# A change to a kernel

A Trainium2 kernel in Tile. Each change is traced through the code before it is run; then its result is given, and at the end why.

## The inputs

From the reference program:

~~~python
D_MODEL = 1024
BATCH = 1
SEQ = 256
DEPTH = 2
HEAD_DIM = 64
ROPE_DIM = HEAD_DIM // 4
ROPE_THETA = 500000.0
Q_BLOCK = 128
LN_EPS = 1e-5
DIFF_HEADS = 4
NSA_HEADS = 8
NSA_KV_HEADS = 2
NSA_CMP_LEN = 32
NSA_CMP_STRIDE = 16
NSA_CMP_HIDDEN = 256
NSA_SEL_LEN = 64
NSA_TOPK = 8
NSA_WINDOW = 512
NSA_Q_BLOCK = 64
NSA_N_BRANCH = 3
NSA_BIG = 1e4
NEG = -1e30
FOX_HEADS = D_MODEL // HEAD_DIM
FOX_WIDTH = FOX_HEADS * HEAD_DIM
D_FF = 4 * D_MODEL
ALPHA = (2 * DEPTH) ** 0.25
BETA = (8 * DEPTH) ** -0.25
N_EVEN = (DEPTH + 1) // 2
N_ODD = DEPTH // 2
DIFF_QK = DIFF_HEADS * 2 * HEAD_DIM
DIFF_V = DIFF_HEADS * 2 * HEAD_DIM
NSA_Q = NSA_HEADS * HEAD_DIM
NSA_KV = NSA_KV_HEADS * HEAD_DIM
EVEN_SPLITS = (DIFF_QK, DIFF_QK, DIFF_V, NSA_Q, NSA_KV, NSA_KV, NSA_KV, NSA_KV, NSA_KV, NSA_KV, NSA_HEADS * NSA_N_BRANCH)
EVEN_COLS = sum(EVEN_SPLITS)
EVEN_MIX = DIFF_V + NSA_Q
ODD_SPLITS = (FOX_WIDTH, FOX_WIDTH, FOX_WIDTH, FOX_HEADS)
ODD_COLS = sum(ODD_SPLITS)
DEPTH_2 = 1
def setup_inputs(seed=0):
    out = dict(first_inputs(seed))
    for name, value in second_inputs(seed + 1).items():
        if name != "x":
            out[name + "_2"] = value
    return out
def setup_inputs(seed=0):
    import zlib
    import numpy as np
    out = dict(_drawn_inputs(seed))
    spreads = {}
    factors = {'diff_subln': 3.785,
     'nsa_pe': 3.171,
     'nsa_cmp_b1': 5.353,
     'norm1_g_2': 2.817,
     'attn_sink_2': 64.0}
    for name, (base, spread) in spreads.items():
        noise = np.random.default_rng([zlib.crc32(name.encode()), seed]).standard_normal(out[name].shape)
        drawn = base * np.exp(spread * noise) if base else spread * noise
        out[name] = __import__('jax').numpy.asarray(drawn.astype(out[name].dtype))
    for name, factor in factors.items():
        out[name] = (out[name] * factor).astype(out[name].dtype)
    return out
~~~

## The kernel

This version passes the check below. Parts that the changes do not touch are left out, as marked.

~~~python
import math
from contextlib import ExitStack
import numpy as np
import concourse.bass as bass
import concourse.tile as tile
from concourse import mybir
from concourse._compat import with_exitstack
F32 = mybir.dt.float32
F32R = mybir.dt.float32r
BF16 = mybir.dt.bfloat16
I32 = mybir.dt.int32
AF = mybir.ActivationFunctionType
ALU = mybir.AluOpType
AX = mybir.AxisListType
P = 128
S = 256
D = 1024
ALPHA = 4.0 ** 0.25
NEG = -1e30
NE = 64
def constants():
    c = {}
# ... lines 23 to 33 left out
    col = np.tile(np.arange(64), 4).astype(np.float32)
# ... lines 35 to 47 left out
    U = (np.arange(S)[:, None] <= np.arange(S)[None]).astype(np.float32)
# ... lines 49 to 63 left out
def tile_net(ctx: ExitStack, tc: tile.TileContext, a, out, dbg=None):
    nc = tc.nc
    te, ve, se, ge, sy = nc.tensor, nc.vector, nc.scalar, nc.gpsimd, nc.sync
    x_in = a["x"][0]
    def dump(name, ap):
        if dbg and name in dbg:
            sy.dma_start(dbg[name], ap)
    def bc(ap, *shape):
        return ap.to_broadcast(list(shape))
    cp = ctx.enter_context(tc.tile_pool(name="cp", bufs=1))
    PSUM = bass.MemoryType.PSUM
    pmm = ctx.enter_context(tc.tile_pool(name="pmm", bufs=2, space=PSUM))
    ptp = ctx.enter_context(tc.tile_pool(name="ptp", bufs=2, space=PSUM))
    sm = ctx.enter_context(tc.tile_pool(name="sm", bufs=4))
    xp = ctx.enter_context(tc.tile_pool(name="xp", bufs=2))
    cur = {}
    def ps(tag):
        pool = {"mm": pmm, "tp": ptp}.get(tag) or cur[tag]
        return pool.tile([P, 512], F32, tag=tag, name="ps_" + tag)
    class psum_phase:
        def __init__(self, **tags):
            self.tags = tags
        def __enter__(self):
            self.es = ExitStack()
            cur.clear()
            for t, n in self.tags.items():
                cur[t] = self.es.enter_context(tc.tile_pool(name="p" + t, bufs=n, space=PSUM))
        def __exit__(self, *e):
            self.es.close()
    ident = cp.tile([P, P], F32, name="ident")
    ge.memset(ident, 0.0)
    ge.affine_select(out=ident, in_=ident, compare_op=ALU.not_equal, fill=1.0, base=0,
                     pattern=[[-1, P]], channel_multiplier=1)
    identb = cp.tile([P, P], BF16, name="identb")
    ve.tensor_copy(identb, ident)
    eps5 = cp.tile([P, 2], F32, name="eps5")
    ve.memset(eps5[:, 0:1], 1e-5)
    ve.memset(eps5[:, 1:2], 1e-6)
    x = xp.tile([P, 2, D], F32, tag="x", name="x0")
    for tb in range(2):
        sy.dma_start(x[:, tb], x_in[tb * P:(tb + 1) * P, :])
    def const(name, shape, src=None):
        t = cp.tile(shape, F32, name="c_" + name)
        sy.dma_start(t, a[name] if src is None else src)
        return t
# ... lines 109 to 113 left out
    maskb = cp.tile([P, 2, P], BF16, name="maskb")
    ve.tensor_copy(maskb, masks)
    dense = ctx.enter_context(ExitStack())
    xtp = dense.enter_context(tc.tile_pool(name="xtp", bufs=1))
    raw = dense.enter_context(tc.tile_pool(name="raw", bufs=5))
    hlp = dense.enter_context(tc.tile_pool(name="hlp", bufs=4))
    def load(src, k, n):
        t = raw.tile([P, k, n], F32, tag="raw", name="raw")
        sy.dma_start(t, src)
        return t
    def split(v, k, n):
        h = hlp.tile([P, k, n], F32R, tag="wh", name="wh")
        l = hlp.tile([P, k, n], F32R, tag="wl", name="wl")
        se.activation(h, v, AF.Copy)
        ve.tensor_tensor(l, v, h.bitcast(F32), op=ALU.subtract)
        return h, l
    def mm3(o, xh, xl, wh, wl, start, stop):
        te.matmul(o, xh, wh, start=start, stop=False, skip_group_check=True)
        te.matmul(o, xl, wh, start=False, stop=False, skip_group_check=True)
        te.matmul(o, xh, wl, start=False, stop=stop, skip_group_check=True)
# ... lines 134 to 146 left out
    def split_T(xx, xh, xl):
        for tb in range(2):
            for q in range(2):
                b = ps("tp")
                for j in range(4):
                    te.transpose(b[:, j * P:(j + 1) * P], xx[:, tb, (4 * q + j) * P:(4 * q + j + 1) * P], ident)
                hv = xh[:, 4 * q:4 * q + 4, tb * P:(tb + 1) * P]
                bv = b.rearrange("p (j t) -> p j t", j=4)
                se.activation(hv, bv, AF.Copy)
                ve.tensor_tensor(xl[:, 4 * q:4 * q + 4, tb * P:(tb + 1) * P], bv, hv.bitcast(F32), op=ALU.subtract)
    def xT_tiles():
        xh = xtp.tile([P, 8, S], F32R, tag="xh", name="xh")
        xl = xtp.tile([P, 8, S], F32R, tag="xl", name="xl")
        return xh, xl
    lns = ctx.enter_context(ExitStack())
    lnp = lns.enter_context(tc.tile_pool(name="lnp", bufs=1))
    def load_ln(layer, i):
        g = lnp.tile([P, D], F32, tag="lng", name="lng")
        b = lnp.tile([P, D], F32, tag="lnb", name="lnb")
        sy.dma_start(g, bc(a["ln_gain"][layer, i:i + 1, :], P, D))
        sy.dma_start(b, bc(a["ln_bias"][layer, i:i + 1, :], P, D))
        return g, b
    def ln(acc, xx, gb):
        g, b = gb
        y = xp.tile([P, 2, D], F32, tag="x", name="xn")
        for tb in range(2):
            st = sm.tile([P, 2, 6], F32, tag="st", name="st")
# ... lines 174 to 177 left out
            mv = sm.tile([P, 4], F32, tag="mv", name="mv")
# ... lines 179 to 185 left out
    def mlp(xh, xl, wup, wdn, mp):
        acc = [[ps("acc") for _ in range(2)] for _ in range(2)]
        def up(c):
# ... lines 189 to 202 left out
            hh = mp.tile([P, 4, S], F32R, tag="hh", name="hh")
            hl = mp.tile([P, 4, S], F32R, tag="hl", name="hl")
            for i in range(2):
                rr = mp.tile([P, 512], F32, tag="rr", name="rr")
                sq = mp.tile([P, 512], F32, tag="sq", name="sq")
# ... lines 208 to 212 left out
            return hh, hl
        def down(c, hh, hl):
            for r in range(2):
                r0 = c * 512 + r * 256
                t = load(wdn[r0:r0 + 256, :].rearrange("(k p) f -> p k f", p=P), 2, D)
                for k in range(2):
                    fb = 2 * r + k
                    wh, wl = split(t[:, k, :].rearrange("p (a b) -> p a b", a=2), 2, 512)
                    for tb in range(2):
                        s = slice(tb * P, tb * P + P)
                        for hf in range(2):
                            mm3(acc[tb][hf], hh[:, fb, s], hl[:, fb, s], wh[:, hf, :], wl[:, hf, :],
                                c == 0 and fb == 0, c == 7 and fb == 3)
# ... lines 226 to 232 left out
        return acc
    def out_part(mh, ml, w, hf, r, pt, first, last):
        t = load(w[r * 512:(r + 1) * 512, hf * 512:(hf + 1) * 512].rearrange("(k p) f -> p k f", p=P), 4, 512)
        for h2 in range(2):
            wh, wl = split(t[:, 2 * h2:2 * h2 + 2, :], 2, 512)
            for k in range(2):
                kt = 4 * r + 2 * h2 + k
                for tb in range(2):
                    s = slice(tb * P, tb * P + P)
                    mm3(pt[tb], mh[:, kt, s], ml[:, kt, s], wh[:, k, :], wl[:, k, :],
                        first and h2 == 0 and k == 0, last and h2 == 1 and k == 1)
    def rope16(v, H, tb, ap):
        t = ap.tile([P, 8, 16], F32, tag="ropet", name="ropet")
        r = rope[:, tb]
        ge.tensor_tensor(t[:, :H, 0:8], v[:, :, 8:16], bc(r[:, None, 16:24], P, H, 8), op=ALU.mult)
        ge.tensor_tensor(t[:, :H, 8:16], v[:, :, 0:8], bc(r[:, None, 24:32], P, H, 8), op=ALU.mult)
        ge.tensor_tensor(v[:, :, 0:16], v[:, :, 0:16], bc(r[:, None, 0:16], P, H, 16), op=ALU.mult)
        ge.tensor_tensor(v[:, :, 0:16], v[:, :, 0:16], t[:, :H, :], op=ALU.add)
    def to_T(dst, src, n, tb, eng):
        b = ps("tp")
        for j in range(n):
            te.transpose(b[:, j * P:(j + 1) * P], src[:, j * P:(j + 1) * P], ident)
        bv = b[:, :n * P].rearrange("p (j t) -> p j t", j=n)
        o = dst[:, :, tb * P:(tb + 1) * P]
        if eng is se:
            se.copy(o, bv)
        else:
            ve.tensor_copy(o, bv)
    def scores(q, k0, k1, ap, extra=None):
        pt = ap.tile([P, 2, 384], F32, tag="pt", name="pt")
        l = sm.tile([P, 2, 2], F32, tag="l", name="l")
        m = sm.tile([P, 2, 4], F32, tag="m", name="m")
# ... lines 265 to 281 left out
    def p_T(pv, ap, eng):
        b = ps("tp")
        for j in range(3):
            te.transpose(b[:, j * P:(j + 1) * P], pv[:, j * P:(j + 1) * P], ident)
        t = ap.tile([P, 384], F32, tag="pT", name="pT")
        if eng is se:
            se.copy(t, b[:, :384])
        else:
            ve.tensor_copy(t, b[:, :384])
        return t
    def hl_evac(b, mh, ml):
        se.activation(mh, b, AF.Copy)
        ve.tensor_tensor(ml, b, mh.bitcast(F32), op=ALU.subtract)
    def pv_pair(b, pts, v, start):
        for tb in range(2):
            for h in range(2):
                o = b[h * 64:h * 64 + 64, tb * P:S]
                te.matmul(o, v(h, tb), pts[h][:, tb * S:tb * S + S - tb * P], start=start and tb == 0, stop=False,
                          skip_group_check=True)
    xh, xl = xT_tiles()
    split_T(x, xh, xl)
    W = a["w_in_even"][0]
    def mix_tiles(mixp):
        return (mixp.tile([P, 8, S], F32R, tag="mh", name="mh"), mixp.tile([P, 8, S], F32R, tag="ml", name="ml"))
    with ExitStack() as es:
        mh, ml = mix_tiles(es.enter_context(tc.tile_pool(name="mix0", bufs=1)))
        ap = es.enter_context(tc.tile_pool(name="at0", bufs=2))
        a1 = es.enter_context(tc.tile_pool(name="at0s", bufs=1))
        gb = load_ln(0, 0)
        pe_sb = a1.tile([32, P], F32, name="pe_sb")
        sy.dma_start(pe_sb, a["nsa_pe"][0].rearrange("j (a b) d -> (j a) (b d)", b=2))
        b1_sb = a1.tile([64, 256], F32, name="b1_sb")
        for j in range(2):
            sy.dma_start(b1_sb[32 * j:32 * j + 32, :], bc(a["nsa_cmp_b1"][0, j:j + 1, :], 32, 256))
        w2_sb = a1.tile([P, 2, 2, 64], F32, name="w2_sb")
        sy.dma_start(w2_sb, a["nsa_cmp_w2"][0].rearrange("j (k p) d -> p j k d", p=P))
        lp = a1.tile([P, 256], F32, name="lp")
        sy.dma_start(lp, bc(a["diff_lambda"][0:1].rearrange("o a b -> o (a b)"), P, 256))
        g08 = a1.tile([P, P], F32, name="g08")
        sy.dma_start(g08, bc(a["diff_subln"][0:1, :], P, P))
        ve.tensor_scalar(g08, g08, 0.8, None, op0=ALU.mult)
        lt = sm.tile([P, 2, 64], F32, tag="lt", name="lt", bufs=1)
        lpv = lp.rearrange("p (a b c) -> p a b c", a=2, b=2)
        ve.tensor_mul(lt, lpv[:, :, 0, :], lpv[:, :, 1, :])
        ls = sm.tile([P, 4], F32, tag="ls", name="ls", bufs=1)
# ... lines 327 to 330 left out
        peT = a1.tile([P, 2, 16], F32, name="peT")
# ... lines 332 to 340 left out
        for br in ("s", "w"):
            kT[br] = a1.tile([P, 2, S], F32, name="kT" + br)
            v_sb[br] = a1.tile([P, 2, P], F32, name="v" + br)
        def kv_branch(br, psrc, tb):
            kd = ap.tile([P, 2, 2, 64], F32, tag="kd", name="kd")
            ve.tensor_copy(kd, bc(psrc[:, 0:128].rearrange("p (g d) -> p g d", g=2)[:, :, None, :], P, 2, 2, 64))
            rope16(kd.rearrange("p g e d -> p (g e) d"), 4, tb, ap)
            se.copy(v_sb[br][:, tb, :], psrc[:, 128:256])
            to_T(kT[br], kd.rearrange("p g e d -> p (g e d)"), 2, tb, ve)
        CT = [a1.tile([P, 16, 2, 16], F32, name=f"CT{j}") for j in range(2)]
        ptc = [ps("s") for _ in range(2)]
        for tb in range(2):
            h = ap.tile([P, 4, 2, 64], F32, tag="hc", name="hc")
# ... lines 354 to 370 left out
        gate = a1.tile([P, 2, 24], F32, name="gate")
        for tb in range(2):
            kv_branch("w", c2[tb][:, 0:256], tb)
            se.activation(gate[:, tb], c2[tb][:, 256:280], AF.Exp, scale=-1.0)
        ve.tensor_scalar(gate, gate, 1.0, None, op0=ALU.add)
        ve.reciprocal(gate, gate)
        gv = gate.rearrange("p t (h b) -> p t h b", b=3)
        def qk_chunk(c0, scale, name):
            pt = proj(xh, xl, W, c0, 512)
            T = a1.tile([P, 4, S], F32, name=name)
            for tb in range(2):
                h = ap.tile([P, 8, 64], F32, tag="hq", name="hq")
                se.activation(h.rearrange("p h d -> p (h d)"), pt[tb], AF.Copy, scale=scale)
                rope16(h, 8, tb, ap)
                to_T(T, h.rearrange("p h d -> p (h d)"), 4, tb, ve)
            return T
# ... lines 387 to 394 left out
        hid = a1.tile([64, 256], F32, name="hid")
# ... lines 396 to 400 left out
        hidT = a1.tile([P, 2, 32], F32, name="hidT")
        hidR = a1.tile([P, 2, 2, 4, 16], F32, name="hidR")
        bv = b[:, :128].rearrange("p (k j m) -> p k j m", k=2, j=2)
# ... lines 404 to 413 left out
        vblk = a1.tile([P, 8, 64], F32, name="vblk")
        ve.tensor_tensor(vblk, bc(b2[:, None, 0:64], P, 8, 64), bc(blk[:, :, None], P, 8, 64), op=ALU.mult)
        kcs = a1.tile([32, 2, 64], F32, name="kcs")
        ve.tensor_copy(kcs, bc(b[:32, None, 0:64], 32, 2, 64))
        kct = a1.tile([32, 2, 16], F32, name="kct")
# ... lines 419 to 424 left out
        kcT = a1.tile([P, 32], F32, name="kcT")
        ve.tensor_copy(kcT, b[:, 0:32])
        pcT = a1.tile([P, S], F32, name="pcT")
        for tb in range(2):
# ... lines 429 to 433 left out
            sc = ap.tile([P, 8, 16], F32, tag="scm", name="scm")
            r = sm.tile([P, 2, 8], F32, tag="scr", name="scr")
# ... lines 436 to 448 left out
        def nsa_pair(p):
# ... lines 450 to 453 left out
            for bi, br in ((1, "s"), (2, "w")):
                pt, l = scores(qnT[:, p], kT[br][:, g], kT[br][:, g], ap)
                f = sm.tile([P, 2, 2], F32, tag="f", name="f")
# ... lines 457 to 465 left out
        def diff_head(h, ob, va):
            pt, l = scores(qaT[:, h], kaT[:, h], kaT[:, h], ap)
            f = sm.tile([P, 2, 2], F32, tag="f", name="f")
# ... lines 469 to 483 left out
        va = a1.tile([P, 2, 512], F32, name="va")
        for tb in range(2):
# ... lines 486 to 493 left out
        acc0 = [ps("mm"), ps("mm")]
        out_part(mh, ml, wo, 0, 1, acc0, True, False)
        for qb in range(2):
            sq = ap.tile([P, 512], F32, tag="osq", name="osq")
            se.activation(sq, ob[qb], AF.Square)
            r = sm.tile([P, 4], F32, tag="orr", name="orr")
# ... lines 500 to 502 left out
            on = ap.tile([P, 512], F32, tag="on", name="on")
# ... lines 504 to 512 left out
        if dbg and "mix0" in dbg:
            mt = a1.tile([P, 8, S], F32, name="mt")
            ve.tensor_add(mt, mh.bitcast(F32), ml.bitcast(F32))
            dump("mix0", mt)
        with psum_phase(acc=2):
            out_part(mh, ml, wo, 0, 0, acc0, False, True)
            acc1 = [ps("acc"), ps("acc")]
# ... lines 520 to 525 left out
    def mlp_layer(layer, x):
        gb = load_ln(layer, 1)
        xh, xl = xT_tiles()
        split_T(x, xh, xl)
        with tc.tile_pool(name="mp", bufs=2) as mp, psum_phase(acc=4):
            acc = mlp(xh, xl, a["mlp_w_up"][layer], a["mlp_w_down"][layer], mp)
            return ln(acc, x, gb)
    x = mlp_layer(0, x)
    dump("x2", x)
    if dbg and "stop2" in dbg:
        return
    bp = ctx.enter_context(tc.tile_pool(name="bp", bufs=1, side="right"))
    identr = bp.tile([P, P], F32R, name="identr")
    ve.tensor_copy(identr, ident)
    kTa = bp.tile([P, 2, 512], F32, name="kTa")
    vall = bp.tile([P, 4, P], F32, name="vall")
    nsink = bp.tile([P, 8], F32, name="nsink")
    sy.dma_start(nsink, bc(a["attn_sink_2"][0:1, :], P, 8))
    ve.tensor_scalar(nsink, nsink, -1.0, None, op0=ALU.mult)
    modrow = [bp.tile([P, 512], F32, name=f"mod{g}") for g in range(3)]
    sT = bp.tile([P, 8, 32], F32, name="sT")
    cs = bp.tile([16, 3, P], F32, name="cs")
# ... lines 548 to 557 left out
    def ada(g, wp):
        bt = wp.tile([P, 512], F32, tag="adab", name="adab")
# ... lines 560 to 564 left out
        for kt in range(8):
            t = wp.tile([P, 2048], F32, tag="adaw", name="adaw", bufs=2)
# ... lines 567 to 570 left out
        ve.tensor_tensor(modrow[g], b, bt, op=ALU.add)
    def mod_bcast(which, src, wp):
        g, i0 = which // 2, (which % 2) * 2
        h = wp.tile([P, 512], F32R, tag="mbh", name="mbh")
        l = wp.tile([P, 512], F32R, tag="mbl", name="mbl")
        se.activation(h, modrow[g], AF.Copy)
        ve.tensor_tensor(l, modrow[g], h.bitcast(F32), op=ALU.subtract)
        out = []
        for i in range(2):
            r = 32 * (i0 + i) + src
            e = bc(identr[:, r:r + 1], P, P)
            b = ps("tp")
            te.matmul(b, e, h, start=True, stop=False)
            te.matmul(b, e, l, start=False, stop=True)
            out.append(b)
        return out
    def mod_affine(isc, ish, src, gname, wp):
        A = wp.tile([P, D], F32, tag=f"A{src}", name="A")
        B = wp.tile([P, D], F32, tag=f"B{src}", name="B")
        sy.dma_start(A, bc(a[gname][0:1, :], P, D))
        for i, b in enumerate(mod_bcast(isc, src, wp)):
            s = slice(i * 512, (i + 1) * 512)
            ve.scalar_tensor_tensor(A[:, s], b, 1.0, A[:, s], op0=ALU.add, op1=ALU.mult)
        for i, b in enumerate(mod_bcast(ish, src, wp)):
            se.copy(B[:, i * 512:(i + 1) * 512], b)
        return A, B
    def rms_mod(xx, A, B, hx, wp):
        for tb in range(2):
            scr = wp.tile([P, D], F32, tag="rscr", name="rscr")
            r = sm.tile([P, 2], F32, tag="rms", name="rms")
            se.activation(scr, xx[:, tb], AF.Square, accum_out=r[:, 0:1])
            se.activation(r[:, 0:1], r[:, 0:1], AF.Sqrt, bias=eps5[:, 1:2], scale=1.0 / D)
            ve.reciprocal(r[:, 1:2], r[:, 0:1])
            ve.scalar_tensor_tensor(hx[:, tb], xx[:, tb], r[:, 1:2], A, op0=ALU.mult, op1=ALU.mult)
            ve.tensor_add(hx[:, tb], hx[:, tb], B)
    Wi = a["w_in_2"][0]
    def kv2(pt, slot, rope_fn, wp):
        for tb in range(2):
            kd = wp.tile([P, 2, 2, 64], F32, tag="kd", name="kd")
            ve.tensor_copy(kd, bc(pt[tb][:, 0:128].rearrange("p (g d) -> p g d", g=2)[:, :, None, :], P, 2, 2, 64))
            if rope_fn:
                rope_fn(kd.rearrange("p g e d -> p (g e) d"), 4, tb)
            se.copy(vall[:, 2 * slot + tb, :], pt[tb][:, 128:256])
            to_T(kTa[:, :, slot * S:(slot + 1) * S], kd.rearrange("p g e d -> p (g e d)"), 2, tb, ve)
    with tc.tile_pool(name="cx", bufs=1) as wp, psum_phase(acc=4):
        ada(0, wp)
        A, B = mod_affine(1, 0, 1, "norm1_g_2", wp)
        cx = wp.tile([P, 2, D], F32, name="cx")
        for tb in range(2):
# ... lines 620 to 626 left out
    W = a["w_in_odd"][0]
    with ExitStack() as es:
        mh, ml = mix_tiles(es.enter_context(tc.tile_pool(name="mix1", bufs=1)))
        ap = es.enter_context(tc.tile_pool(name="at1", bufs=2))
        a1 = es.enter_context(tc.tile_pool(name="at1s", bufs=1))
        gb = load_ln(1, 0)
        wf = a1.tile([P, 8, 16], F32, name="wf")
        sy.dma_start(wf, W[:, 3072:3088].rearrange("(k p) f -> p k f", p=P))
        wfh = a1.tile([P, 8, 16], F32R, name="wfh")
        wfl = a1.tile([P, 8, 16], F32R, name="wfl")
        se.activation(wfh, wf, AF.Copy)
        ve.tensor_tensor(wfl, wf, wfh.bitcast(F32), op=ALU.subtract)
        fb = a1.tile([P, 16], F32, name="fb")
        sy.dma_start(fb, bc(a["fox_f_bias"][0:1, :], P, 16))
        cum = a1.tile([P, 2, S], F32, name="cum")
# ... lines 642 to 650 left out
        z = a1.tile([P, 6, 32], F32, name="z")
# ... lines 652 to 666 left out
        for tb in range(2):
            te.matmul(cq[:16, :S], z[:, 5, tb * 16:tb * 16 + 16], cum[:, tb, :], start=tb == 0, stop=tb == 1)
        zero = a1.tile([P, S], F32, name="zero")
        ge.memset(zero, 0.0)
        CK = a1.tile([P, S], F32R, name="CK")
# ... lines 672 to 674 left out
        E = a1.tile([P, 16], F32R, name="E")
        ve.tensor_tensor(E, ident[:, 0:16], ident[:, 32:48], op=ALU.add)
        va = a1.tile([P, 2, D], F32, name="fva")
        fqT = [a1.tile([P, 4, S], F32, name=f"fq{i}") for i in range(2)]
        fkT = [a1.tile([P, 4, S], F32, name=f"fk{i}") for i in range(2)]
        for half in range(2):
            for T, c0, sc_ in ((fqT, 0, 0.125), (fkT, 1024, 1.0)):
                pt = proj(xh, xl, W, c0 + half * 512, 512)
                for tb in range(2):
                    h = ap.tile([P, 512], F32, tag="hq", name="hq")
# ... lines 685 to 689 left out
            for p4 in range(4):
                p = half * 4 + p4
                def extra(b, h):
                    e = bc(E[:, 2 * p + h:2 * p + h + 1], P, P)
                    te.matmul(b[:, 0:P], e, CK[:, 0:P], start=False, stop=False, skip_group_check=True)
                    te.matmul(b[:, P:384], e, CK, start=False, stop=False, skip_group_check=True)
                pt, l = scores(fqT[half][:, p4], fkT[half][:, p4], fkT[half][:, p4], ap, extra)
                f = sm.tile([P, 2, 2], F32, tag="f", name="f")
# ... lines 698 to 707 left out
        acc0 = [ps("mm"), ps("mm")]
        out_part(mh, ml, wo, 0, 0, acc0, True, False)
        pa.__exit__()
        with psum_phase(acc=2):
            out_part(mh, ml, wo, 0, 1, acc0, False, True)
            acc1 = [ps("acc"), ps("acc")]
# ... lines 714 to 717 left out
    with tc.tile_pool(name="ad", bufs=1) as wp:
# ... lines 719 to 725 left out
    with tc.tile_pool(name="hx", bufs=1) as wp:
        A, B = mod_affine(1, 0, 0, "norm1_g_2", wp)
        hx = wp.tile([P, 2, D], F32, name="hx")
# ... lines 729 to 731 left out
    with ExitStack() as es:
        mh, ml = mix_tiles(es.enter_context(tc.tile_pool(name="mix2", bufs=1)))
        ap = es.enter_context(tc.tile_pool(name="at2", bufs=2))
        a1 = es.enter_context(tc.tile_pool(name="at2s", bufs=1))
        pa = psum_phase(s=3, o=1)
        pa.__enter__()
        ropex = a1.tile([P, 2, 64], F32, name="ropex")
        sy.dma_start(ropex, a["ropex"])
        band = a1.tile([P, 2, 4 * S], F32, name="band")
        sy.dma_start(band, a["band"])
        rcnt = a1.tile([P, 4, S], F32, name="rcnt")
        sy.dma_start(rcnt.rearrange("p g t -> p (g t)"), bc(a["rcnt"], P, 4 * S))
        pw = a1.tile([P, 4, P], F32, name="pw")
        sy.dma_start(pw, a["pool_w_2"][0].rearrange("g c d -> c g d"))
        psc = a1.tile([4, P], F32, name="psc")
        sy.dma_start(psc, a["pool_scale_2"][0].rearrange("(g p) -> g p", p=P))
        psT = a1.tile([P, 4], F32, name="psT")
# ... lines 749 to 751 left out
        def ropex_fn(v, H, tb):
# ... lines 753 to 757 left out
            t = ap.tile([P, 2, 8, 2, 16], F32, tag="rx", name="rx")
# ... lines 759 to 765 left out
        qT = a1.tile([P, 4, S], F32, name="qT")
        pt = proj(xh, xl, Wi, 0, 512)
        for tb in range(2):
            h = ap.tile([P, 8, 64], F32, tag="hq", name="hq")
# ... lines 770 to 772 left out
        for p in range(4):
            g = p // 2
            PT = [ap.tile([P, 4, S], F32, tag=f"PT{h}", name="PT") for h in range(2)]
            for qb in range(2):
                bs = [ps("s"), ps("s")]
                m = sm.tile([P, 2], F32, tag="m2", name="m2")
                l = sm.tile([P, 3, 2], F32, tag="l2", name="l2")
                pt = ap.tile([P, 2, 512], F32, tag="pt", name="pt")
# ... lines 781 to 812 left out
        psb = a1.tile([P, 2, 512], F32, name="psb")
        pt = proj(xh, xl, Wi, 768, 512)
        for tb in range(2):
            se.copy(psb[:, tb], pt[tb])
        for g in range(4):
# ... lines 818 to 820 left out
            d = ap.tile([P, S], F32, tag="pd", name="pd")
# ... lines 822 to 827 left out
        wo = a["w_out_2"][0]
        acc0 = [ps("mm"), ps("mm")]
        out_part(mh, ml, wo, 0, 1, acc0, True, False)
        pa.__exit__()
        with psum_phase(acc=2), tc.tile_pool(name="g1p", bufs=1) as gp:
            out_part(mh, ml, wo, 0, 0, acc0, False, True)
            acc1 = [ps("acc"), ps("acc")]
            out_part(mh, ml, wo, 1, 1, acc1, True, False)
            out_part(mh, ml, wo, 1, 0, acc1, False, True)
            G1 = gp.tile([P, D], F32, name="G1")
            for i, b in enumerate(mod_bcast(2, 0, gp)):
                se.copy(G1[:, i * 512:(i + 1) * 512], b)
            x5 = xp.tile([P, 2, D], F32, tag="x", name="x5")
            for tb in range(2):
                for hf in range(2):
                    s = slice(hf * 512, (hf + 1) * 512)
                    ve.tensor_tensor(x5[:, tb, s], (acc0, acc1)[hf][tb], G1[:, s], op=ALU.mult)
                    ve.tensor_add(x5[:, tb, s], x5[:, tb, s], x[:, tb, s])
        x = x5
    moe = ctx.enter_context(ExitStack())
    mo1 = moe.enter_context(tc.tile_pool(name="mo1", bufs=1, side="right"))
    xgh = mo1.tile([P, 2, 8, P], F32R, name="xgh")
    xgl = mo1.tile([P, 2, 8, P], F32R, name="xgl")
    Rr = mo1.tile([P, 2, S], F32R, name="Rr")
    posm = mo1.tile([P, 2, NE], F32, name="posm")
    cnt = mo1.tile([1, 32], I32, name="cnt")
    iota = mo1.tile([P, 4, NE], F32, name="iota")
    ge.iota(iota, pattern=[[NE, 4], [1, NE]], base=0, channel_multiplier=0, allow_small_or_imprecise_dtypes=True)
    G2 = mo1.tile([P, D], F32, name="G2")
    acc_p = moe.enter_context(tc.tile_pool(name="pacc", bufs=4, space=PSUM))
    acc = [[acc_p.tile([P, 512], F32, tag="acc", name="acc") for _ in range(2)] for _ in range(2)]
    with ExitStack() as es:
        a1 = es.enter_context(tc.tile_pool(name="rt", bufs=1))
        A, B = mod_affine(4, 3, 0, "norm2_g_2", a1)
        for i, b in enumerate(mod_bcast(5, 0, a1)):
            se.copy(G2[:, i * 512:(i + 1) * 512], b)
        hx = a1.tile([P, 2, D], F32, name="hx2")
# ... lines 865 to 868 left out
        for tb in range(2):
# ... lines 870 to 872 left out
        wr = a1.tile([P, 8, NE], F32, name="wr")
        sy.dma_start(wr, a["w_router_2"][0].rearrange("(k p) e -> p k e", p=P))
        rb = a1.tile([P, NE], F32, name="rb")
        sy.dma_start(rb, bc(a["router_bias_2"][0:1, :], P, NE))
        wrh = a1.tile([P, 8, NE], F32R, name="wrh")
        wrl = a1.tile([P, 8, NE], F32R, name="wrl")
        se.activation(wrh, wr, AF.Copy)
        ve.tensor_tensor(wrl, wr, wrh.bitcast(F32), op=ALU.subtract)
# ... lines 881 to 886 left out
        sc = a1.tile([P, 2, NE], F32, name="rsc")
        se.activation(sc, lg[:, 0:128].rearrange("p (t e) -> p t e", t=2), AF.Sigmoid)
        bi = a1.tile([P, 2, NE], F32, name="rbi")
        ve.tensor_tensor(bi, sc, bc(rb[:, None, :], P, 2, NE), op=ALU.add)
        bg = bi.rearrange("p t (g e) -> p (t g) e", e=8)
        m = a1.tile([P, 4, 16], F32, name="rm")
        eq = a1.tile([P, 16, 8], F32, name="req")
# ... lines 894 to 901 left out
        gs = a1.tile([P, 2, 16], F32, name="rgs")
# ... lines 903 to 905 left out
        v8 = a1.tile([P, 2, 8], F32, name="rv8")
        gr = a1.tile([P, 2, 16], F32, name="rgr")
        mask = a1.tile([P, 2, NE], F32, name="rmask")
        for tb in range(2):
# ... lines 910 to 915 left out
        for tb in range(2):
            ve.max(out=v8[:, tb], in_=bi[:, tb])
            ve.match_replace(out=mask[:, tb], in_to_replace=v8[:, tb], in_values=bi[:, tb], imm_value=1e30)
        ve.tensor_scalar(mask, mask, 1e30, None, op0=ALU.is_equal)
        gt = a1.tile([P, 2, NE], F32, name="rgt")
        rs = a1.tile([P, 2], F32, name="rrs")
        ve.tensor_tensor(gt, sc, mask, op=ALU.mult)
        ve.tensor_reduce(rs, gt, axis=AX.X, op=ALU.add)
        ve.reciprocal(rs, rs)
        for tb in range(2):
# ... lines 926 to 929 left out
        mkb = a1.tile([P, 2, NE], BF16, name="mkb")
        ve.tensor_copy(mkb, mask)
        tri = a1.tile([P, P], BF16, name="tri")
        ones = a1.tile([P, P], BF16, name="ones")
        ge.memset(ones, 1.0)
        ge.affine_select(out=tri, in_=ones, compare_op=ALU.is_gt, fill=0.0, base=0, pattern=[[1, P]],
                         channel_multiplier=-1)
# ... lines 937 to 943 left out
        ve.tensor_scalar(posm, posm, 1.0, None, op0=ALU.subtract)
        cf = a1.tile([1, 32], F32, name="cf")
        ve.tensor_reduce(cf, pq[:1, 128:192].rearrange("p (a b) -> p a b", b=2), axis=AX.X, op=ALU.max)
        ve.tensor_copy(cnt, cf)
        ap = es.enter_context(tc.tile_pool(name="shp", bufs=2))
# ... lines 949 to 958 left out
        hsh = a1.tile([P, 2, S], F32R, name="hsh")
        hsl = a1.tile([P, 2, S], F32R, name="hsl")
        for tb in range(2):
            sg = ap.tile([P, S], F32, tag="ssg", name="ssg")
# ... lines 963 to 969 left out
        for k in range(2):
            wh, wl = split(t[:, k, :].rearrange("p (a b) -> p a b", a=2), 2, 512)
            for tb in range(2):
                s = slice(tb * P, tb * P + P)
                for hf in range(2):
                    mm3(acc[tb][hf], hsh[:, k, s], hsl[:, k, s], wh[:, hf, :], wl[:, hf, :], k == 0, False)
    dense.close()
    wes = ctx.enter_context(ExitStack())
    wp = wes.enter_context(tc.tile_pool(name="wp", bufs=4))
    mp = wes.enter_context(tc.tile_pool(name="mop", bufs=2))
    def expert_w(e):
        w = wp.tile([P, 2, 8, S], F32, tag="wgu", name="wgu")
        sy.dma_start(w[:, 0], a["w_gate_2"][0, e].rearrange("(p j) f -> p j f", j=8))
        sy.dma_start(w[:, 1], a["w_up_2"][0, e].rearrange("(p j) f -> p j f", j=8))
        d = wp.tile([P, 2, D], F32, tag="wd", name="wd")
        sy.dma_start(d, a["w_down_2"][0, e].rearrange("(p j) f -> p j f", j=2))
        return w, d
    def select(e0, n, r):
        sel = mp.tile([P, 2, n, NE], F32R, tag=f"sel{n}", name="sel", bufs=n // 2)
        for tb in range(2):
            ve.tensor_tensor(sel[:, tb, :n], bc(iota[:, r, None, :], P, n, NE),
                             bc(posm[:, tb, e0:e0 + n, None], P, n, NE), op=ALU.is_equal)
        return sel
    def gather(sel, n):
        xe = mp.tile([P, 8, n * NE], F32, tag=f"xe{n}", name="xe", bufs=n // 2)
        N = n * NE
        for j2 in range(4):
            b = ps("tp")
            for j in range(2):
                o = b[:, j * S:j * S + N]
                for tb in range(2):
                    rhs = sel[:, tb, :n].rearrange("p e s -> p (e s)")
                    te.matmul(o, xgh[:, tb, 2 * j2 + j, :], rhs, start=tb == 0, stop=False)
                    te.matmul(o, xgl[:, tb, 2 * j2 + j, :], rhs, start=False, stop=tb == 1)
            bv = b.rearrange("p (j n) -> p j n", j=2)[:, :, :N]
            if j2 % 2:
                se.copy(xe[:, 2 * j2:2 * j2 + 2, :N], bv)
            else:
                ve.tensor_copy(xe[:, 2 * j2:2 * j2 + 2, :N], bv)
        return xe
    def pair(e0, sel, xe, q, W):
        b = ps("tp")
        for tb in range(2):
            te.matmul(b[:, tb * S:(tb + 1) * S], sel[:, tb, 2 * q:2 * q + 2].rearrange("p e s -> p (e s)"), Rr[:, tb, :],
                      start=True, stop=True)
        bv = b.rearrange("p (t n) -> p t n", t=2)
        sT_ = mp.tile([P, 2, P], F32R, tag="selT", name="selT")
        se.activation(sT_, bv[:, :, 0:P], AF.Copy)
        gsl = mp.tile([P, 1], F32, tag="gsl", name="gsl")
        for h in range(2):
            hs = slice(64 * h, 64 * h + 64)
            gvw = bv[hs, :, P:S].rearrange("p t (l e) -> p t l e", l=2)[:, :, :, e0 + h]
            ve.tensor_reduce(gsl[hs], gvw, axis=AX.XY, op=ALU.add)
        gu = ps("mm")
        for j in range(8):
            for h in range(2):
                te.matmul(gu[64 * h:64 * h + 64, :], xe[:, j, (2 * q + h) * NE:(2 * q + h + 1) * NE], W[h][0][:, :, j, :],
                          start=j == 0, stop=j == 7, skip_group_check=True)
        sg = mp.tile([P, S], F32, tag="sg", name="sg")
        se.activation(sg, gu[:, 0:S], AF.Silu)
        hh = mp.tile([P, 2, P], F32, tag="hh2", name="hh2")
        ve.tensor_tensor(hh.rearrange("p j q -> p q j"), sg.rearrange("p (q j) -> p q j", j=2),
                         gu[:, S:512].rearrange("p (q j) -> p q j", j=2), op=ALU.mult)
        b = ps("tp")
        for j in range(2):
            te.transpose(b[:, j * P:(j + 1) * P], hh[:, j, :], ident)
        hT = mp.tile([P, 2, P], F32, tag="hT2", name="hT2")
        se.copy(hT, b[:, 0:S].rearrange("p (j n) -> p j n", j=2))
        for hf in range(2):
            y = ps("mm")
            for j in range(2):
                for h in range(2):
                    te.matmul(y[64 * h:64 * h + 64, :], hT[:, j, 64 * h:64 * h + 64],
                              W[h][1][:, j, hf * 512:(hf + 1) * 512], start=j == 0, stop=j == 1, skip_group_check=True)
            yh = mp.tile([P, 512], F32R, tag="yh", name="yh")
            yl = mp.tile([P, 512], F32R, tag="yl", name="yl")
            se.activation(yh, y, AF.Copy, scale=gsl)
            ve.scalar_tensor_tensor(yl, y, gsl, yh.bitcast(F32), op0=ALU.mult, op1=ALU.subtract)
            for tb in range(2):
                te.matmul(acc[tb][hf], sT_[:, tb, :], yh, start=False, stop=False, skip_group_check=True)
                te.matmul(acc[tb][hf], sT_[:, tb, :], yl, start=False, stop=True, skip_group_check=True)
    for quad in range(NE // 4):
        sel = select(4 * quad, 4, 0)
        xe = gather(sel, 4)
        for q in range(2):
            e0 = 4 * quad + 2 * q
            Wt = [expert_w(e0), expert_w(e0 + 1)]
            pair(e0, sel, xe, q, Wt)
            tc.no_sync_barrier()
            nv = nc.values_load(cnt[0:1, e0 // 2:e0 // 2 + 1], min_val=0, max_val=256)
            def more(r):
                if r == 4:
                    return
                with tc.If(nv > 64 * r):
                    s2 = select(e0, 2, r)
                    pair(e0, s2, gather(s2, 2), 0, Wt)
                    more(r + 1)
            more(1)
            tc.no_sync_barrier()
    wes.close()
    fin = moe.enter_context(tc.tile_pool(name="fin", bufs=2))
    fg = fin.tile([P, D], F32, tag="fg", name="fg", bufs=1)
    sy.dma_start(fg, bc(a["final_g_2"][None, :], P, D))
    for tb in range(2):
        y = fin.tile([P, D], F32, tag="fy", name="fy")
        r = sm.tile([P, 2], F32, tag="rms", name="rms")
        for hf in range(2):
            s = slice(hf * 512, (hf + 1) * 512)
            ve.tensor_tensor(y[:, s], acc[tb][hf], G2[:, s], op=ALU.mult)
            ve.tensor_add(y[:, s], y[:, s], x[:, tb, s])
        scr = fin.tile([P, D], F32, tag="fs", name="fs")
        se.activation(scr, y, AF.Square, accum_out=r[:, 0:1])
# ... lines 1082 to 1085 left out
_INS = ['x', 'ln_gain', 'ln_bias', 'mlp_w_up', 'mlp_w_down', 'w_in_even', 'w_out_even', 'diff_lambda', 'diff_subln',
# ... lines 1087 to 1090 left out
_OUTS = [((1, 256, 1024), 'float32')]
def kernel(**inputs):
# ... lines 1093 to 1100 left out
    for name, a in data.items():
        arrays[f"in_{name}_dram"] = a
        args[name] = nc.dram_tensor(f"in_{name}_dram", a.shape, _mybir.dt.from_np(a.dtype), kind="ExternalInput").ap()
    outs = []
    for i, (shape, dtype) in enumerate(_OUTS):
        dt = _mybir.dt.from_np(np.dtype(dtype))
        outs.append(nc.dram_tensor(f"out_{i}_dram", shape, dt, kind="ExternalOutput").ap())
# ... lines 1108 to 1112 left out
~~~

## The check

Each version is built for the chip and then run in the instruction-level simulator with its race detector on. The run must end, and the outputs must be finite and agree with the reference within bounds. A version can fail by a data race, a semaphore race, a deadlock, NaN or inf, wrong values, a read of memory that it has not written, or a refusal by the build. The simulator fills memory that was never written with NaN and refuses most reads of bytes that still belong to an earlier tile. Tile gives a tile its slot at its first write; tiles of one tag take their slots in the order in which the code first writes them, while other ready work may be reordered; a deadlock over slots is found when the kernel is built. The race detector takes semaphore waits and drains, with what follows from them, as order. Queue order serves between TensorE's matmuls and transposes, except in the row-tile case below; on another engine it does not order a compute instruction's write after an earlier compute instruction's read, whatever the distance. It also counts as data races, when nothing orders them, two engines on one PSUM bank and 32-partition quadrant, reads included; two matmuls from different row tiles of one tiling mode into one bank and quadrant; and two Pool instructions in which different Q7 cores both read or both write the same 16 partitions, the cores being counted from each operand's start partition. A wait on an engine's compute instruction covers its earlier compute instructions. Most reads of SBUF or PSUM bytes last written under another tensor's name are refused, padding included.

## Change 1, to the kernel above

~~~diff
--- before.py
+++ after.py
@@ -115,8 +115,8 @@
     ve.tensor_copy(maskb, masks)
     dense = ctx.enter_context(ExitStack())
     xtp = dense.enter_context(tc.tile_pool(name="xtp", bufs=1))
-    raw = dense.enter_context(tc.tile_pool(name="raw", bufs=5))
-    hlp = dense.enter_context(tc.tile_pool(name="hlp", bufs=4))
+    raw = dense.enter_context(tc.tile_pool(name="raw", bufs=4))
+    hlp = dense.enter_context(tc.tile_pool(name="hlp", bufs=3))
     def load(src, k, n):
         t = raw.tile([P, k, n], F32, tag="raw", name="raw")
         sy.dma_start(t, src)
@@ -534,7 +534,17 @@
     dump("x2", x)
     if dbg and "stop2" in dbg:
         return
-    bp = ctx.enter_context(tc.tile_pool(name="bp", bufs=1, side="right"))
+    mo1 = ctx.enter_context(tc.tile_pool(name="mo1", bufs=1, side="right"))
+    xgh = mo1.tile([P, 2, 8, P], F32R, name="xgh")
+    xgl = mo1.tile([P, 2, 8, P], F32R, name="xgl")
+    Rr = mo1.tile([P, 2, S], F32R, name="Rr")
+    posm = mo1.tile([P, 2, NE], F32, name="posm")
+    cnt = mo1.tile([1, 32], I32, name="cnt")
+    iota = mo1.tile([P, 5, NE], F32, name="iota")
+    ge.iota(iota, pattern=[[NE, 5], [1, NE]], base=0, channel_multiplier=0, allow_small_or_imprecise_dtypes=True)
+    Gm = mo1.tile([P, D], F32, name="Gm")
+    bps = ctx.enter_context(ExitStack())
+    bp = bps.enter_context(tc.tile_pool(name="bp", bufs=1, side="right"))
     identr = bp.tile([P, P], F32R, name="identr")
     ve.tensor_copy(identr, ident)
     kTa = bp.tile([P, 2, 512], F32, name="kTa")
@@ -569,10 +579,10 @@
                 te.matmul(b[32 * i:32 * i + 32, :], sT[:, kt, :], t[:, i * 512:(i + 1) * 512], start=kt == 0,
                           stop=kt == 7, skip_group_check=True)
         ve.tensor_tensor(modrow[g], b, bt, op=ALU.add)
-    def mod_bcast(which, src, wp):
+    def mod_bcast(which, src):
         g, i0 = which // 2, (which % 2) * 2
-        h = wp.tile([P, 512], F32R, tag="mbh", name="mbh")
-        l = wp.tile([P, 512], F32R, tag="mbl", name="mbl")
+        h = xgh[:, 0, 0:4].rearrange("p a b -> p (a b)")
+        l = xgl[:, 0, 0:4].rearrange("p a b -> p (a b)")
         se.activation(h, modrow[g], AF.Copy)
         ve.tensor_tensor(l, modrow[g], h.bitcast(F32), op=ALU.subtract)
         out = []
@@ -588,10 +598,10 @@
         A = wp.tile([P, D], F32, tag=f"A{src}", name="A")
         B = wp.tile([P, D], F32, tag=f"B{src}", name="B")
         sy.dma_start(A, bc(a[gname][0:1, :], P, D))
-        for i, b in enumerate(mod_bcast(isc, src, wp)):
+        for i, b in enumerate(mod_bcast(isc, src)):
             s = slice(i * 512, (i + 1) * 512)
             ve.scalar_tensor_tensor(A[:, s], b, 1.0, A[:, s], op0=ALU.add, op1=ALU.mult)
-        for i, b in enumerate(mod_bcast(ish, src, wp)):
+        for i, b in enumerate(mod_bcast(ish, src)):
             se.copy(B[:, i * 512:(i + 1) * 512], b)
         return A, B
     def rms_mod(xx, A, B, hx, wp):
@@ -829,38 +839,28 @@
         acc0 = [ps("mm"), ps("mm")]
         out_part(mh, ml, wo, 0, 1, acc0, True, False)
         pa.__exit__()
-        with psum_phase(acc=2), tc.tile_pool(name="g1p", bufs=1) as gp:
+        with psum_phase(acc=2):
             out_part(mh, ml, wo, 0, 0, acc0, False, True)
             acc1 = [ps("acc"), ps("acc")]
             out_part(mh, ml, wo, 1, 1, acc1, True, False)
             out_part(mh, ml, wo, 1, 0, acc1, False, True)
-            G1 = gp.tile([P, D], F32, name="G1")
-            for i, b in enumerate(mod_bcast(2, 0, gp)):
-                se.copy(G1[:, i * 512:(i + 1) * 512], b)
+            for i, b in enumerate(mod_bcast(2, 0)):
+                se.copy(Gm[:, i * 512:(i + 1) * 512], b)
             x5 = xp.tile([P, 2, D], F32, tag="x", name="x5")
             for tb in range(2):
                 for hf in range(2):
                     s = slice(hf * 512, (hf + 1) * 512)
-                    ve.tensor_tensor(x5[:, tb, s], (acc0, acc1)[hf][tb], G1[:, s], op=ALU.mult)
+                    ve.tensor_tensor(x5[:, tb, s], (acc0, acc1)[hf][tb], Gm[:, s], op=ALU.mult)
                     ve.tensor_add(x5[:, tb, s], x5[:, tb, s], x[:, tb, s])
         x = x5
     moe = ctx.enter_context(ExitStack())
-    mo1 = moe.enter_context(tc.tile_pool(name="mo1", bufs=1, side="right"))
-    xgh = mo1.tile([P, 2, 8, P], F32R, name="xgh")
-    xgl = mo1.tile([P, 2, 8, P], F32R, name="xgl")
-    Rr = mo1.tile([P, 2, S], F32R, name="Rr")
-    posm = mo1.tile([P, 2, NE], F32, name="posm")
-    cnt = mo1.tile([1, 32], I32, name="cnt")
-    iota = mo1.tile([P, 4, NE], F32, name="iota")
-    ge.iota(iota, pattern=[[NE, 4], [1, NE]], base=0, channel_multiplier=0, allow_small_or_imprecise_dtypes=True)
-    G2 = mo1.tile([P, D], F32, name="G2")
     acc_p = moe.enter_context(tc.tile_pool(name="pacc", bufs=4, space=PSUM))
     acc = [[acc_p.tile([P, 512], F32, tag="acc", name="acc") for _ in range(2)] for _ in range(2)]
     with ExitStack() as es:
         a1 = es.enter_context(tc.tile_pool(name="rt", bufs=1))
         A, B = mod_affine(4, 3, 0, "norm2_g_2", a1)
-        for i, b in enumerate(mod_bcast(5, 0, a1)):
-            se.copy(G2[:, i * 512:(i + 1) * 512], b)
+        for i, b in enumerate(mod_bcast(5, 0)):
+            se.copy(Gm[:, i * 512:(i + 1) * 512], b)
         hx = a1.tile([P, 2, D], F32, name="hx2")
         rms_mod(x, A, B, hx, a1)
         dump("hx2", hx)
@@ -974,8 +974,10 @@
                 for hf in range(2):
                     mm3(acc[tb][hf], hsh[:, k, s], hsl[:, k, s], wh[:, hf, :], wl[:, hf, :], k == 0, False)
     dense.close()
+    bps.close()
+    NB = 5
     wes = ctx.enter_context(ExitStack())
-    wp = wes.enter_context(tc.tile_pool(name="wp", bufs=4))
+    wp = wes.enter_context(tc.tile_pool(name="wp", bufs=NB))
     mp = wes.enter_context(tc.tile_pool(name="mop", bufs=2))
     def expert_w(e):
         w = wp.tile([P, 2, 8, S], F32, tag="wgu", name="wgu")
@@ -984,38 +986,44 @@
         d = wp.tile([P, 2, D], F32, tag="wd", name="wd")
         sy.dma_start(d, a["w_down_2"][0, e].rearrange("(p j) f -> p j f", j=2))
         return w, d
-    def select(e0, n, r):
-        sel = mp.tile([P, 2, n, NE], F32R, tag=f"sel{n}", name="sel", bufs=n // 2)
-        for tb in range(2):
-            ve.tensor_tensor(sel[:, tb, :n], bc(iota[:, r, None, :], P, n, NE),
-                             bc(posm[:, tb, e0:e0 + n, None], P, n, NE), op=ALU.is_equal)
+    def select(e0):
+        sel = mp.tile([P, 2, 4, NE], F32R, tag="sel", name="sel")
+        for tb in range(2):
+            ve.tensor_tensor(sel[:, tb], bc(iota[:, 0, None, :], P, 4, NE),
+                             bc(posm[:, tb, e0:e0 + 4, None], P, 4, NE), op=ALU.is_equal)
+        return sel
+    def select2(e0, r):
+        sel = mp.tile([P, 2, 4, NE], F32R, tag="sel", name="selo")
+        for tb in range(2):
+            for i in range(2):
+                ve.tensor_tensor(sel[:, tb, 2 * i:2 * i + 2], bc(iota[:, r + i, None, :], P, 2, NE),
+                                 bc(posm[:, tb, e0:e0 + 2, None], P, 2, NE), op=ALU.is_equal)
         return sel
     def gather(sel, n):
-        xe = mp.tile([P, 8, n * NE], F32, tag=f"xe{n}", name="xe", bufs=n // 2)
-        N = n * NE
+        xe = mp.tile([P, 8, n * NE], F32, tag="xe", name="xe")
         for j2 in range(4):
             b = ps("tp")
             for j in range(2):
-                o = b[:, j * S:j * S + N]
+                o = b[:, j * S:(j + 1) * S]
                 for tb in range(2):
-                    rhs = sel[:, tb, :n].rearrange("p e s -> p (e s)")
+                    rhs = sel[:, tb].rearrange("p e s -> p (e s)")
                     te.matmul(o, xgh[:, tb, 2 * j2 + j, :], rhs, start=tb == 0, stop=False)
                     te.matmul(o, xgl[:, tb, 2 * j2 + j, :], rhs, start=False, stop=tb == 1)
-            bv = b.rearrange("p (j n) -> p j n", j=2)[:, :, :N]
+            bv = b.rearrange("p (j n) -> p j n", j=2)
             if j2 % 2:
-                se.copy(xe[:, 2 * j2:2 * j2 + 2, :N], bv)
+                se.copy(xe[:, 2 * j2:2 * j2 + 2], bv)
             else:
-                ve.tensor_copy(xe[:, 2 * j2:2 * j2 + 2, :N], bv)
+                ve.tensor_copy(xe[:, 2 * j2:2 * j2 + 2], bv)
         return xe
-    def pair(e0, sel, xe, q, W):
+    def stage_a(e0, sel, xe, q, W, sfx=""):
         b = ps("tp")
         for tb in range(2):
             te.matmul(b[:, tb * S:(tb + 1) * S], sel[:, tb, 2 * q:2 * q + 2].rearrange("p e s -> p (e s)"), Rr[:, tb, :],
                       start=True, stop=True)
         bv = b.rearrange("p (t n) -> p t n", t=2)
-        sT_ = mp.tile([P, 2, P], F32R, tag="selT", name="selT")
+        sT_ = mp.tile([P, 2, P], F32R, tag="selT" + sfx, name="selT", bufs=1 if sfx else 2)
         se.activation(sT_, bv[:, :, 0:P], AF.Copy)
-        gsl = mp.tile([P, 1], F32, tag="gsl", name="gsl")
+        gsl = mp.tile([P, 1], F32, tag="gsl" + sfx, name="gsl")
         for h in range(2):
             hs = slice(64 * h, 64 * h + 64)
             gvw = bv[hs, :, P:S].rearrange("p t (l e) -> p t l e", l=2)[:, :, :, e0 + h]
@@ -1025,15 +1033,17 @@
             for h in range(2):
                 te.matmul(gu[64 * h:64 * h + 64, :], xe[:, j, (2 * q + h) * NE:(2 * q + h + 1) * NE], W[h][0][:, :, j, :],
                           start=j == 0, stop=j == 7, skip_group_check=True)
-        sg = mp.tile([P, S], F32, tag="sg", name="sg")
+        sg = mp.tile([P, S], F32, tag="sg", name="sg", bufs=1)
         se.activation(sg, gu[:, 0:S], AF.Silu)
-        hh = mp.tile([P, 2, P], F32, tag="hh2", name="hh2")
+        hh = mp.tile([P, 2, P], F32, tag="hh2" + sfx, name="hh2", bufs=1 if sfx else 2)
         ve.tensor_tensor(hh.rearrange("p j q -> p q j"), sg.rearrange("p (q j) -> p q j", j=2),
                          gu[:, S:512].rearrange("p (q j) -> p q j", j=2), op=ALU.mult)
+        return sT_, gsl, hh
+    def stage_b(sT_, gsl, hh, W, sfx=""):
         b = ps("tp")
         for j in range(2):
             te.transpose(b[:, j * P:(j + 1) * P], hh[:, j, :], ident)
-        hT = mp.tile([P, 2, P], F32, tag="hT2", name="hT2")
+        hT = mp.tile([P, 2, P], F32, tag="hT2", name="hT2", bufs=1)
         se.copy(hT, b[:, 0:S].rearrange("p (j n) -> p j n", j=2))
         for hf in range(2):
             y = ps("mm")
@@ -1048,24 +1058,46 @@
             for tb in range(2):
                 te.matmul(acc[tb][hf], sT_[:, tb, :], yh, start=False, stop=False, skip_group_check=True)
                 te.matmul(acc[tb][hf], sT_[:, tb, :], yl, start=False, stop=True, skip_group_check=True)
-    for quad in range(NE // 4):
-        sel = select(4 * quad, 4, 0)
-        xe = gather(sel, 4)
-        for q in range(2):
-            e0 = 4 * quad + 2 * q
-            Wt = [expert_w(e0), expert_w(e0 + 1)]
-            pair(e0, sel, xe, q, Wt)
-            tc.no_sync_barrier()
-            nv = nc.values_load(cnt[0:1, e0 // 2:e0 // 2 + 1], min_val=0, max_val=256)
-            def more(r):
-                if r == 4:
-                    return
-                with tc.If(nv > 64 * r):
-                    s2 = select(e0, 2, r)
-                    pair(e0, s2, gather(s2, 2), 0, Wt)
-                    more(r + 1)
-            more(1)
-            tc.no_sync_barrier()
+    NP = NE // 2
+    W = {}
+    def load_w(e):
+        if e < NE:
+            W.setdefault(e // 2, []).append(expert_w(e))
+    def overflow(n, nv):
+        e0 = 2 * n
+        with tc.If(nv > 64):
+            sel = select2(e0, 1)
+            xe = gather(sel, 4)
+            st = stage_a(e0, sel, xe, 0, W[n], "o")
+            stage_b(*st, W[n], "o")
+            with tc.If(nv > 128):
+                st = stage_a(e0, sel, xe, 1, W[n], "o")
+                stage_b(*st, W[n], "o")
+                with tc.If(nv > 192):
+                    sel = select2(e0, 3)
+                    xe = gather(sel, 4)
+                    st = stage_a(e0, sel, xe, 0, W[n], "o")
+                    stage_b(*st, W[n], "o")
+    for e in range(NB):
+        load_w(e)
+    sels = {0: select(0)}
+    xes = {0: gather(sels[0], 4)}
+    st = stage_a(0, sels[0], xes[0], 0, W[0])
+    for n in range(NP):
+        stage_b(*st, W[n])
+        if n + 1 < NP:
+            q = (n + 1) // 2
+            st = stage_a(2 * n + 2, sels[q], xes[q], (n + 1) % 2, W[n + 1])
+        if n % 2 == 0 and n + 2 < NP:
+            q = n // 2 + 1
+            sels[q] = select(4 * q)
+            xes[q] = gather(sels[q], 4)
+        tc.no_sync_barrier()
+        nv = nc.values_load(cnt[0:1, n:n + 1], min_val=0, max_val=256)
+        overflow(n, nv)
+        tc.no_sync_barrier()
+        load_w(2 * n + NB)
+        load_w(2 * n + 1 + NB)
     wes.close()
     fin = moe.enter_context(tc.tile_pool(name="fin", bufs=2))
     fg = fin.tile([P, D], F32, tag="fg", name="fg", bufs=1)
@@ -1075,7 +1107,7 @@
         r = sm.tile([P, 2], F32, tag="rms", name="rms")
         for hf in range(2):
             s = slice(hf * 512, (hf + 1) * 512)
-            ve.tensor_tensor(y[:, s], acc[tb][hf], G2[:, s], op=ALU.mult)
+            ve.tensor_tensor(y[:, s], acc[tb][hf], Gm[:, s], op=ALU.mult)
             ve.tensor_add(y[:, s], y[:, s], x[:, tb, s])
         scr = fin.tile([P, D], F32, tag="fs", name="fs")
         se.activation(scr, y, AF.Square, accum_out=r[:, 0:1])
~~~

### Trace

1. The diff, in order.
- `raw` goes from 5 to 4 buffers and `hlp` from 4 to 3.
- `mo1` (`xgh`, `xgl`, `Rr`, `posm`, `cnt`, `iota`, new `Gm`) opens before `bp`, both on the right side. `bp` moves into `bps`, and `iota` has 5 rows.
- `mod_bcast` uses views of `xgh` and `xgl` in place of tags `mbh` and `mbl`.
- `g1p` goes, and `G1` and `G2` become `Gm`.
- `bps.close()` comes before the experts, and `wp` has 5 buffers.
- `select`, `select2` and `gather` share tags `sel` and `xe`.
- `pair` becomes `stage_a` and `stage_b`, with "o" tags for overflow.
- The pair loop is pipelined, with weights loaded ahead.

2. Space in the phase of `mix2`. `mo1` holds 8192+8192+2048+512+128+1280+4096 = 24448 bytes. The old peak had `g1p` open: 4096+2048+2048 = 8192. `raw` gives back 8192, and `hlp` gives back 4096+4096. The net is 24448-8192-16384 = -128 bytes, so the peak lies 128 bytes below one that was built.

3. Space in the phase of `mix1`, which had no `g1p`. Above the common base it holds `lnp` 8192, mix 16384, `at1` 2*(2048+3072+1536) = 13312 and `a1` about 31104, together 68992. `mix2` holds 16384, `at2` 2*18432 = 36864 and `a1` about 23584, together 76832. `mix1` is the smaller over the same base, so it is bounded by step 2. The layer-0 attention closes before `mo1` opens.

4. Space for the experts. `wp` is 5*(16384+8192) = 122880. `mop` is 4096 (`sel`), 16384 (`xe`), 2048+1024 (`selT`, `selTo`), 128 (`gsl` tags), 1024 (`sg`), 2048+1024 (`hh2` tags), 1024 (`hT2`) and 8192 (`yh`, `yl`), together 36992. The sum is 159872. In `mix2` the parts gone by now are 16384+32768+24576+76832 plus `bp` at more than 15000, above 165000. The rest is common to both, so this phase fits.

5. Pool order. On the right, `mo1` is below and `bp` on top, and `bps.close()` removes the top. Does a later line read a `bp` tile? The expert code reads `ident` (from `cp`), `xgh`, `xgl`, `Rr`, `posm`, `iota`, `cnt`, `Gm` and `acc`. None of these lives in `bp`.

6. `mod_bcast`. `xgh[:, 0, 0:4].rearrange("p a b -> p (a b)")` is 512 contiguous F32R elements, starting 4-byte aligned. ScalarE writes `h`, VectorE reads its bits and writes `l`, and TensorE reads both. All are SBUF operands of the tile's own name. The second call overwrites `h` after the first call's four matmuls, and Tile tracks that write after read on the tile. Could a later call destroy gathered activations? The last call is `mod_bcast(5, 0)`, before `rms_mod` fills `hx2`. The activations can enter `xgh` only after that.

7. `Gm`. It is written from `mod_bcast(2, 0)`, read in the `x5` products, then overwritten from `mod_bcast(5, 0)`. The second write is on ScalarE and the reads are on VectorE, so queue order would not serve. Both touch the same tile, so the dependency becomes a wait. The final loop reads the second value, which is what `G2` held.

8. Weight slots by hand. Before the loop, e=0..4 fill five slots: `W[0]`=[0,1], `W[1]`=[2,3], `W[2]`=[4].
- n=0 uses `W[0]`, then `W[1]`, then `W[0]` again in overflow. Afterwards experts 5 and 6 take the slots of 0 and 1.
- n=1 runs `stage_a` with `W[2]`=[4,5], both present. Then 7 and 8 replace 2 and 3.
- n=15 needs 32 and 33 for `stage_a`, and loads reach 2*14+6 = 34.
- n=29 loads 63 and skips 64. n=31 runs only `stage_b` and overflow.
Each new tile follows every reader of the slot it needs, so no cycle arises.

9. `sel` and `xe` have two slots each. At n=0, `stage_a` of pair 1 is the last reader of `sels[0]`, and then `sels[1]` is written. Overflow's `select2(e0, 1)` takes the slot freed by `sels[0]`. Under `nv > 192` another `sel` is made while `sels[1]` is still needed at n=1. Does it take that slot? Slots come from a free pool, and the first overflow tile's last reader, `stage_a(e0, sel, xe, 1, ...)`, is already past, so that slot is the free one. Never more than two are live. At n=1 only `sels[1]` and one overflow tile are live; n=2 repeats n=0. `xe` runs identically.

10. State held across the overflow block: `selT`, `gsl` and `hh2` of pair n+1. Overflow uses `selTo`, `gslo` and `hh2o`, so it takes no slot of theirs. A single `selTo` suffices, since each `stage_b` precedes the next `stage_a`. `sg` and `hT2` with one buffer are consumed inside their stage.

11. Overflow values. `select2(e0, 1)` places row 1 in entries 0:2 and row 2 in 2:4, and `stage_a` with q=0 and q=1 reads exactly these, with `xe` columns (2q+h)*64. Row 3 comes under `nv > 192`. Row 4 covers positions 256..319, which no token has with 256 tokens, and its half is not consumed. All four entries are written for both `tb`, so `gather` reads no stale bytes.

12. PSUM. `gather` fills 256 columns for j=0 and completes that sum before the `start` of j=1 clears the bank's bits; only bits are cleared, as the Trainium skill's PSUM page says. `gu` and `y` are split at partition 64, so their halves lie in different quadrants. `tp` and `mm` tiles are local to a stage, and none is held over the If. `acc` is still only added to with `start=False`.

13. Indices: pair n+1 uses quad (n+1)//2 and half (n+1)%2. For n=0 that is quad 0, q=1, e0=2; for n=30 it is quad 15, q=1, e0=62. The last selection, at n=28, is quad 15. `cnt[0:1, n:n+1]` equals the old `e0 // 2` column.

14. Fewer dense buffers. In `down` and `out_part` one `wh`/`wl` pair is consumed before the next is made, so 3 suffice. The bodies of `proj` and of `up` in `mlp` are left out, so whether either keeps four splits live cannot be read.

15. Forecast. The printed lines show no fault. The riskiest new access is the fourth `sel`/`xe` tile inside `nv > 192`, closed by the last reader of the first overflow tile, `st = stage_a(e0, sel, xe, 1, W[n], "o")`. The remaining doubt is a slot deadlock from `hlp` at 3 in the unseen `up`.

Verdict before the run: it passes the check (chance of passing: 79 in 100).

### Result

The version deadlocked.

~~~text
DeadlockException: Deadlock detected!
Tile selo_7986 (needed by I-7985, BassTileConditionalBlock from kernel.py::1068) is waiting for a slot of tag 'sel' of pool 'mop' (bufs=2); only 1 of that tag's slots is held (by sel_7926), but this control-flow block can't start until as many are free as its body uses.
If the tiles on a line above must be live at the same time, raise bufs= for their tag or give some of them another tag.
  line 1140, in kernel: with _tile.TileContext(nc) as tc:
~~~

## Trying a fix

The message says that the conditional block writing `selo_7986` cannot start: tag `sel` of pool `mop` has 2 slots, and `sel_7926` holds one. The code's tiles fit this: `if n % 2 == 0 and n + 2 < NP:` makes the next quad's selection before `overflow(n, nv)`, and the next pair's `stage_a` needs it afterwards. The outer `with tc.If(nv > 64):` contains two `select2` calls, so its body asks for 2 slots with 2-1 = 1 free. Step 9 let the slots turn over inside that block, while the first `sel` is also read inside the `nv > 128` block enclosing the second. Tag `xe` has the same count. A repair must leave one tile of each tag per outer block. Making `nv > 192` a separate outer block does that without more space; `bufs=3` would cost 2048+8192 bytes.

~~~diff
--- before.py
+++ after.py
@@ -1074,9 +1074,9 @@
                 st = stage_a(e0, sel, xe, 1, W[n], "o")
                 stage_b(*st, W[n], "o")
-                with tc.If(nv > 192):
-                    sel = select2(e0, 3)
-                    xe = gather(sel, 4)
-                    st = stage_a(e0, sel, xe, 0, W[n], "o")
-                    stage_b(*st, W[n], "o")
+        with tc.If(nv > 192):
+            sel = select2(e0, 3)
+            xe = gather(sel, 4)
+            st = stage_a(e0, sel, xe, 0, W[n], "o")
+            stage_b(*st, W[n], "o")
     for e in range(NB):
         load_w(e)
~~~

Each outer block now writes one `sel` and one `xe`, so the held selection and the block's tile fit the two slots, and the first block's tiles are free before the second starts. A count above 192 also passes 64 and 128, so the same rows are added in the same order. The space total is unchanged. The remaining risks are two consecutive blocks sharing `nv`, single-buffer tags reused inside a block, and a space or race fault that the deadlock hid. Chance of passing: 82 in 100.

The patched version passed the check.

The run confirms that `sel` and `xe` fit their two slots once `nv > 192` is its own outer block; it was not run on a chip. The patch cures the fault, keeps prefetch and `NB = 5`, and gives up only the nesting: a count of 64 or less now meets two outer tests. In the cause, "the next pair's `stage_a`" should be that of pair n+2, since pair n+1's runs before `overflow(n, nv)`. Nor must every repair leave one tile of each tag per outer block: a third slot of both tags would meet the count as well, if the space allows it.

## Why change 1 failed

Before the change `more` reached three `select` calls under nested Ifs with one `sel2` slot, and passed. There each `s2` was read at its own level before `more(r + 1)`. In the change the first `sel` is read inside `with tc.If(nv > 128):`, which is scheduled as one unit, so it likely stays held until that block ends. The separate tags `sel2` and `xe2` also kept overflow clear of the main tiles.

On a chip. The build stops while the instructions are being ordered, so no program exists and nothing reaches a chip.

The trace in hindsight. Step 9 went wrong. It asked the right question about `nv > 192`, then closed it with "that slot is the free one" and "Never more than two are live". It took the last reader in textual order as the point of release, though that reader sits inside the block that also contains `select2(e0, 3)`.

Counting the whole block at n=0 gives `sels[1]` plus two overflow tiles, three against two slots. At n=1 the count is the same, because pair 3 still needs `sels[1]`. The nesting and the prefetch placed before `overflow(n, nv)` were both printed.

Step 15 repeated the false closure as the riskiest access. Its remaining doubt, `hlp` at 3, is not a fault: the patched version keeps that value and passes. The space of step 4 and the weight schedule of step 8 also stand in the patched version, with `NB = 5` unchanged.

To carry over. When tiles are prefetched across a Tile If, count slots per tag for the whole block at its entry: those held for readers after it, plus as many of the tag's slots as its body uses, nested Ifs included. A tile written before a nested If and read inside it should be counted as held for all of that nested block.
